# A change to a kernel

A Trainium2 kernel in raw Bass. Each change is traced through the code before it is run; then its result is given, and at the end why.

## The inputs

From the reference program:

~~~python
D_MODEL = 1024
BATCH = 1
SEQ = 1024
DEPTH = 1
POOL_WINDOWS = (2, 4, 8, 16)
N_POOL_GROUPS = len(POOL_WINDOWS)
POOL_WIDTH = D_MODEL
POOL_GROUP = POOL_WIDTH // N_POOL_GROUPS
HEAD_DIM = 64
N_Q_HEADS = D_MODEL // HEAD_DIM
N_KV_HEADS = 2
GQA_GROUP = N_Q_HEADS // N_KV_HEADS
WINDOW = 128
BLOCK = 128
ROPE_DIM = HEAD_DIM // 4
ROPE_THETA = 500000.0
Q_WIDTH = N_Q_HEADS * HEAD_DIM
KV_WIDTH = N_KV_HEADS * HEAD_DIM
D_FF = 2816
CONV_WIDTH = 3
EPS = 1e-6
IN_WIDTH = POOL_WIDTH + Q_WIDTH + 2 * KV_WIDTH + 2 * D_MODEL
DEPTH_2 = 2
CTX_LEN = 256
GRID_W = 64
Q_BLOCK = 128
ROPE_THETA_2 = 10000.0
NORM_EPS = 1e-6
N_MIXERS = 2
GQA_HEADS = 16
GQA_KV_HEADS = 4
GQA_GROUP_2 = GQA_HEADS // GQA_KV_HEADS
GQA_HEAD_DIM = 64
GQA_WIDTH = GQA_HEADS * GQA_HEAD_DIM
GQA_KV_WIDTH = GQA_KV_HEADS * GQA_HEAD_DIM
GQA_IN_COLS = 2 * GQA_KV_WIDTH + 2 * GQA_WIDTH
GQA_CTX_COLS = 2 * GQA_KV_WIDTH
MLA_HEADS = 16
MLA_NOPE = 64
MLA_ROPE = 32
MLA_V = 64
MLA_Q_LORA = 384
def setup_inputs(seed=0):
    out = dict(first_inputs(seed))
    for name, value in second_inputs(seed + 1).items():
        if name != "x":
            out[name + "_2"] = value
    return out
def setup_inputs(seed=0):
    import zlib
    import numpy as np
    out = dict(_drawn_inputs(seed))
    spreads = {}
    factors = {'b_gate': 2.956,
     'q_norm': 8.0,
     'k_norm': 8.0,
     'sinks': 8.0,
     'conv_b': 4.179,
     'ctx_2': 8.0,
     'c_ctx_2': 4.734,
     'l0_b_mod_2': 8.0,
     'l0_norm_2': 8.0,
     'l0_q_norm_2': 8.0,
     'l0_k_norm_2': 8.0,
     'l1_b_mod_2': 8.0,
     'l1_norm_2': 8.0,
     'l1_kv_a_norm_2': 8.0,
     'l1_q_a_norm_2': 8.0,
     'l1_w_q_b_2': 5.495,
     'l1_q_norm_2': 8.0,
     'l1_k_nope_norm_2': 8.0,
     'l1_k_rope_norm_2': 8.0}
    for name, (base, spread) in spreads.items():
        noise = np.random.default_rng([zlib.crc32(name.encode()), seed]).standard_normal(out[name].shape)
        drawn = base * np.exp(spread * noise) if base else spread * noise
        out[name] = __import__('jax').numpy.asarray(drawn.astype(out[name].dtype))
    for name, factor in factors.items():
        out[name] = (out[name] * factor).astype(out[name].dtype)
    return out
~~~

## The kernel

This version passes the check below. Parts that the changes do not touch are left out, as marked.

~~~python
from contextlib import ExitStack
import numpy as np
import concourse.bass as bass
from concourse import mybir
F32 = mybir.dt.float32
R32 = mybir.dt.float32r
I32 = mybir.dt.int32
ALU = mybir.AluOpType
ACT = mybir.ActivationFunctionType
AX = mybir.AxisListType
P = 128
D = 1024
KT = D // P
S = 1024
CTX = 256
N = S + CTX
C = 512
DFF = 2816
FT = DFF // P
# ... lines 20 to 22 left out
PAD = 16
MASKED = -1e30
LN_EXP = "natural_log_exp_and_others"
CHUNKS_X = [(0, C), (C, C)]
CHUNKS_ALL = [(0, C), (C, C), (S, CTX)]
# ... lines 28 to 34 left out
VEC_AT = {}
# ... lines 36 to 58 left out
    def __init__(self, spec, p0, u0):
        self.name, self.array, self.first, self.panels, self.cols, upp = spec
        self.units_of = {"kv": [2, 8], "l0_v": [10, 0], "l1_a": [2, 2, 2, 3, 3, 3], "l1_knv": [0] * 4, "l1_qg": [4, 2] * 8}.get(self.name) or [upp] * self.panels
        self.upp = upp
        self.p0, self.u0 = p0, u0
        self.units = sum(self.units_of)
# ... lines 65 to 76 left out
def mixed_program(nc, A, out):
    ctx = ExitStack()
    with ctx:
        def sem(name):
            return ctx.enter_context(nc.semaphore(name))
        def dram(name, shape):
            return nc.dram_tensor(name, shape, F32, kind="Internal").ap()
        class Scope:
            def __init__(self):
                self.stack = ExitStack()
            def sb(self, name, shape, dt=F32, side="left"):
                return self.stack.enter_context(nc.sbuf_tensor(name, shape, dt, side=side))
# ... lines 89 to 95 left out
        MOD = base.sb("MOD", [P, 48, 2])
        MOD_A = [base.sb(f"MOD_A{l}", [P, KT, 2]) for l in range(2)]
        ident = base.sb("ident", [P, P], R32)
        ident_f = base.sb("ident_f", [P, P])
        ones = base.sb("ones", [P, P], R32)
        blocks = base.sb("blocks", [P, P], R32)
        zero = base.sb("zero", [P, 1])
        PBX = ctx.enter_context(nc.psum_tensor("PBX", [P, 3 * C], F32))
        PB = [PBX[:, b * C:b * C + C] for b in range(3)]
        PMX = ctx.enter_context(nc.psum_tensor("PMX", [P, 3 * C], F32))
        PD = [ctx.enter_context(nc.psum_tensor(f"PD{b}", [P, C], F32)) for b in range(2)]
# ... lines 107 to 125 left out
        def end_phase(eng, name, wait=True):
# ... lines 127 to 130 left out
        def wait_phase(eng, k, on_pe=True):
# ... lines 132 to 134 left out
        def pairs(eng, count, body, peel=False):
# ... lines 136 to 181 left out
        def split_stream(pool, st, norm=None):
# ... lines 183 to 199 left out
        def ring_sp(sp, st, beside=None):
# ... lines 201 to 211 left out
        def project(pe, st, chunks, HH, HL, banks, kt=KT, ready=None, beside=None, first=None, sums=None, tail=None):
# ... lines 213 to 274 left out
        def add_residual(dve, st, chunks, banks, gate=None, beside=None, to=None):
# ... lines 276 to 352 left out
            def __init__(self, name, scope, chunks, gain, shift, HH, HL, src, first=0, kt=KT, dim=D, ring=4):
                self.RING = ring
                self.src, self.first, self.kt, self.dim = src, first, kt, dim
                self.chunks, self.gain, self.shift, self.HH, self.HL = chunks, gain, shift, HH, HL
                self.SQ = [scope.sb(f"{name}_sq{b}", [P, C]) for b in range(self.RING)]
                self.T = [scope.sb(f"{name}_t{b}", [P, C]) for b in range(2)]
                self.RS = [scope.sb(f"{name}_rs{b}", [P, C]) for b in range(2)]
                self.sq, self.acc, self.rs, self.t, self.hi, self.lo = norm_sems
                self.j0, self.c0 = norms_before
                norms_before[0] += len(chunks) * kt
                norms_before[1] += len(chunks)
# ... lines 364 to 432 left out
            def __init__(self, st, chunks, gain, shift, T):
                self.st, self.chunks, self.gain, self.shift = st, chunks, gain, shift
                self.order = [2, 0, 1] if len(chunks) > st.upp else list(range(len(chunks)))
                self.nch = len(chunks)
                self.T = T
                self.sq, self.acc, self.sum, self.rs, self.t, self.hi, self.lo = ahead_sems
                self.j0, self.c0, self.a0 = ahead_before
                ahead_before[0] += KT * len(chunks)
                ahead_before[1] += len(chunks)
                ahead_before[2] += KT * len(chunks) + 1
# ... lines 443 to 520 left out
        HH = h1.sb("h1_hi", [P, KT, S], R32, "right")
        HL = h1.sb("h1_lo", [P, KT, S], R32, "right")
# ... lines 523 to 534 left out
        UP, SA, SB = [pool_scope.sb(f"pool_{x}", [P, PAD + S]) for x in ("u", "sa", "sb")]
# ... lines 536 to 619 left out
            def __init__(self, name, scope):
                def two(what, dt=F32):
                    return [scope.sb(f"{name}_{what}{b}", [P, C], dt) for b in range(2)]
                self.ZG, self.SQ, self.RS = two("zg"), two("sq"), two("rs")
                self.QH, self.QL = two("qh", R32), two("ql", R32)
                self.ZS, self.T1 = scope.sb(f"{name}_zs", [P, C]), scope.sb(f"{name}_t1", [P, C])
# ... lines 626 to 628 left out
            def __init__(self, units, bufs, rows, dim, gain, sums, tables, mask, evacuated=None):
                self.evacuated = unit_evac if evacuated is None else evacuated
                self.b, self.rows, self.dim, self.gain, self.sums = bufs, rows, dim, gain, sums
                self.tables, self.mask = tables, mask
                self.links = 6 if tables else 2
                (self.sq, self.mean, self.rs, self.link, self.split, *self.stored) = head_sems
                self.j0, self.l0 = heads_before
                heads_before[0] += units
                heads_before[1] += units * self.links
# ... lines 638 to 686 left out
        def body_units(st, chunks, per_panel=1):
            return [(s, m, c, o, n) for s in range(2) for m in range(per_panel) for c, (o, n) in enumerate(chunks)]
        def lagged(eng, st, U, begin, finish, finish_first=False, after=None):
# ... lines 690 to 701 left out
        def heads_act(act, hd, st, chunks, banks, per_panel=1):
# ... lines 703 to 711 left out
        def heads_dve(dve, hd, st, chunks, per_panel=1):
# ... lines 713 to 722 left out
        def heads_pe(pe, hd, st, chunks, banks, HH, HL, kt=KT, per_panel=1, width=P, ready=None):
# ... lines 724 to 739 left out
        def heads_sp(sp, hd, st, chunks, stores, per_panel=1):
# ... lines 741 to 752 left out
            def __init__(self, name, scope, width):
                self.width = width
                self.VH = [scope.sb(f"{name}_hi{b}", [P, width], R32) for b in range(2)]
                self.VL = [scope.sb(f"{name}_lo{b}", [P, width], R32) for b in range(2)]
                self.hi, self.stored = sem(f"{name}_hi"), [sem(f"{name}_stored{b}") for b in range(2)]
# ... lines 758 to 877 left out
        B = P
# ... lines 879 to 908 left out
        X = x_scope.sb("X", [P, KT, N], side="right")
# ... lines 910 to 1017 left out
            def bcast(K):
                pe.wait_ge(a1["diag"], K + 1)
                if K:
                    pe.wait_ge(a1["row"], K)
                pe.matmul(swa_BC, ones[:, :], swa_D[K % 2][:, :, :], start=True, stop=True).then_inc(a1["bcast"], 1)
# ... lines 1023 to 1114 left out
            def probs(K):
                m = 2 * B if K % 8 < 7 else B
                act.wait_ge(a1["scores"], K + 1)
                if K >= 2:
                    act.wait_ge(a1["lo"], K - 1)
                s = swa_S[K % 2][:, :].rearrange("p (h s) -> p h s", h=2)[:, :, 0:m]
                act.activation(swa_PF[K % 2][:, :, 0:m], s, ACT.Exp, scale=sc).then_inc(a1["exp"], 1)
                if K >= 3:
                    act.wait_ge(a1["pv"], K - 2)
                act.wait_ge(a1["exp"], K + 1)
                act.activation(swa_PH[K % 4][:, :, 0:m], swa_PF[K % 2][:, :, 0:m], ACT.Copy).then_inc(a1["hi"], 1)
            def rden(f):
                act.wait_ge(a1["den"], f + 1)
                if f:
                    act.wait_ge(a1["fin"], f)
                act.activation(swa_RD[0:64], swa_DN[64:128], ACT.Ln).then_inc(a1["rden"], 1)
                act.wait_ge(a1["rden"], 2 * f + 1)
                act.activation(swa_RD[0:64], swa_RD[0:64], ACT.Exp, scale=-1.0).then_inc(a1["rden"], 1)
# ... lines 1133 to 1179 left out
        def swa_dve(dve):
# ... lines 1181 to 1189 left out
            def evac(m):
# ... lines 1191 to 1193 left out
                if m >= 2:
                    before, was_attn, _ = gate_kind(m - 2)
# ... lines 1196 to 1201 left out
            def gated(m):
                p, _, c = gate_kind(m)
# ... lines 1204 to 1206 left out
            def maxima(K):
                p, t = K // 8, K % 8
                m = B if t == 0 else 2 * B
                dve.wait_ge(a1["max"], K + 1)
                mx = swa_MX.rearrange("p (h s) -> p h s", h=2)[:, :, 0:m]
                dve.tensor_reduce(swa_M[K % 2][:, :], mx, AX.X, ALU.max, negate=True).then_inc(a1["masked"], 1)
                dve.wait_ge(a1["masked"], K + 1)
                dve.tensor_tensor(swa_M[K % 2][:, :], swa_M[K % 2][:, :], swa_NS[:, 2 * p:2 * p + 2], ALU.min)\
                   .then_inc(a1["mlink"], 1)
                dve.wait_ge(a1["mlink"], K + 1)
                if K >= 2:
                    dve.wait_ge(a1["bcast"], K - 1)
                dve.tensor_tensor(swa_D[K % 2][:, :, :], ident_f[:, :].unsqueeze(1).to_broadcast([P, 2, B]),
                                  swa_M[K % 2][:, :].unsqueeze(2).to_broadcast([P, 2, B]), ALU.mult).then_inc(a1["diag"], 1)
# ... lines 1221 to 1225 left out
            def final(f):
# ... lines 1227 to 1234 left out
                T = swa_T[:, :, :].rearrange("p t s -> p (t s)")
# ... lines 1236 to 1239 left out
                dve.tensor_tensor(MIX[:, p, tok], MIX[:, p, tok], T, ALU.add).then_inc(a1["fin"], 1)
# ... lines 1241 to 1287 left out
        class MixSplit:
            def __init__(self, name, scope, src, n):
                self.src, self.n = src, n
                self.H = scope.sb(f"{name}_hi", [P, KT, n], R32)
                self.L = scope.sb(f"{name}_lo", [P, KT, n], R32)
                self.hi, self.lo = sem(f"{name}_hi_done"), sem(f"{name}_lo_done")
# ... lines 1294 to 1355 left out
        def ffn_pe(pe):
            for g, (f0, nf) in enumerate(FFN_GROUPS):
                project(pe, STREAM[f"up{g}"], CHUNKS_X, FH, FL, 4, ready=norm2.ready(pe) if g == 0 else None,
                        first="together" if g == 0 else None, sums=lambda c: norm2.pe_sum(pe, c))
# ... lines 1360 to 1362 left out
        def ffn_act(act):
            act.wait_ge(conv_pad, 2)
            for g, (f0, nf) in enumerate(FFN_GROUPS):
                st = STREAM[f"up{g}"]
                act.wait_ge(unit_evac, EVAC_CREDIT + st.u0)
                with act.Fori(0, nf) as i:
                    for u in range(4):
# ... lines 1370 to 1373 left out
                        act.activation(CU[s][:, 2 + c * C:2 + c * C + C], BANK[u], ACT.Copy).then_inc(unit_evac, 1)
# ... lines 1375 to 1378 left out
        def ffn_dve(dve):
            for s in range(2):
                dve.memset(CU[s][:, 0:2], 0.0).then_inc(conv_pad, 1)
            dve.sem_inc(conv_step, CR_CONV)
            dve.sem_inc(hidden, CR_HID)
            for g, (f0, nf) in enumerate(FFN_GROUPS):
                st = STREAM[f"up{g}"]
                with dve.Fori(0, nf) as i:
                    for s in range(2):
                        dve.wait_ge(unit_evac, i * 4 + (EVAC_CREDIT + st.u0 + 2 * s + 2))
                        dve.wait_ge(hidden, i * 3 + (3 * f0 + CR_HID))
                        at, col = VEC_AT["conv_w"], s * FT + f0
# ... lines 1391 to 1393 left out
                        dve.tensor_scalar(y, CU[s][:, 2:2 + S], w(2), VEC[:, bass.ds(i + (VEC_AT["conv_b"] + col), 1)],
                                          ALU.mult, ALU.add).then_inc(conv_step, 1)
                        for j in (1, 0):
                            dve.wait_ge(conv_step, i * 6 + (6 * f0 + CR_CONV + 3 * s + 2 - j))
                            dve.scalar_tensor_tensor(out=y, in0=CU[s][:, j:j + S], scalar=w(j), in1=y,
                                                     op0=ALU.mult, op1=ALU.add).then_inc(conv_step, 1)
# ... lines 1400 to 1402 left out
                    dve.tensor_tensor(h, CY[0][:, :], CY[1][:, :], ALU.mult).then_inc(hidden, 1)
                    dve.wait_ge(hidden, i * 3 + (3 * f0 + CR_HID + 1))
                    dve.tensor_tensor(CY[1][:, :], CY[0][:, :], CY[1][:, :], ALU.mult).then_inc(hidden, 1)
# ... lines 1406 to 1412 left out
        class SiluGates:
            def __init__(self, name, scope, st, chunks, banks):
                self.st, self.chunks, self.banks = st, chunks, banks
                self.U = 2 * len(chunks)
                self.before = st.first // 2 * 16
                self.G = [scope.sb(f"{name}{u}", [P, C]) for u in range(self.U)]
                self.stored = gate_stored
# ... lines 1420 to 1426 left out
            def act(self, act):
                if not self.before:
                    for u in range(self.U):
                        act.sem_inc(self.stored[u], 16)
                with act.Fori(0, self.st.panels // 2) as i:
                    for u in range(self.U):
# ... lines 1433 to 1435 left out
                        act.activation(self.G[u][:, 0:n], BANK[u % self.banks][:, 0:n], ACT.Silu).then_inc(unit_evac, 1)
            def sp(self, sp):
                def body(i, last):
                    load_next(sp, self.st, i, last)
                    for u in range(self.U):
                        s, c = divmod(u, len(self.chunks))
                        o, n = self.chunks[c]
                        sp.wait_ge(unit_evac, i * self.U + (EVAC_CREDIT + self.st.u0 + u + 1))
                        sp.dma_start(gate_d[bass.ds(i * 2 + (self.st.first + s), 1), :, o:o + n].rearrange("o p n -> (o p) n"),
                                     self.G[u][:, 0:n]).then_inc(self.stored[u], 16)
# ... lines 1446 to 1521 stand in the diff
                k %= self.SB
                mine = self.dve_lo(k)
                count = sum(1 for x in range(k + 1) if self.dve_lo(x) == mine)
                n = self.n_dve if mine else self.n_pool
                eng.wait_ge(self.lo_dve if mine else self.lo_pool, i * n + (b * n + count))
            def load_kv(self, sp, q, kv_row):
                K, V = self.K[q], self.V[q]
                kh, kl = kh_d[bass.ds(kv_row, 64), :], kl_d[bass.ds(kv_row, 64), :]
                if self.mla:
                    parts = [(K[0][0:64, :], kh), (K[1][0:64, :], kl)]
                else:
                    parts = [(K[0][0:64, :], kh), (K[0][64:128, :], kl), (K[1][0:64, :], kh)]
# ... lines 1534 to 1537 left out
            def load_q(self, sp, q, h):
                Q, r = self.Q[q], self.dim
                qh, ql = qh_d[bass.ds(h * r, r), 0:self.nq], ql_d[bass.ds(h * r, r), 0:self.nq]
                parts = [(Q[0][0:r, :], qh), (Q[1][0:r, :], ql)] + ([] if self.mla else [(Q[0][64:128, :], qh)])
# ... lines 1542 to 1546 left out
            def const_dve(self, dve, q):
                dve.memset(self.V[q][0][:, :, 64:128].bitcast(F32), 1.0).then_inc(self.const[q], 1)
                dve.memset(self.V[q][1][:, :, 64:128].bitcast(F32), 0.0).then_inc(self.const[q], 1)
                dve.memset(self.K[q][0 if self.mla else 1][self.row:self.row + 1, :].bitcast(F32), 1.0)\
                   .then_inc(self.const[q], 1)
            def sp(self, sp, beside=None):
                if self.mla:
                    self.const_sp(sp, 1)
# ... lines 1555 to 1679 stand in the diff
                def body(i, last):
                    for k in range(self.SB):
                        if not self.dve_lo(k):
# ... lines 1683 to 1705 stand in the diff
                    x = q * NC + c
# ... lines 1707 to 1731 stand in the diff
        LH = lay0.sb("l0_hi", [P, KT, N], R32)
        LL = lay0.sb("l0_lo", [P, KT, N], R32)
        l0norm.into(LH, LL)
        TAB0 = [lay0.sb(f"l0_table{t}", [P, N]) for t in range(2)]
        tmp = Scope()
        gates0 = SiluGates("l0_gate1", tmp, STREAM["l0_g1"], CHUNKS_ALL, 6)
        tmp.close()
        tables_loaded = sem("tables_loaded")
        tmp = Scope()
# ... lines 1741 to 1745 left out
        tmp = Scope()
# ... lines 1747 to 1773 left out
        NT = N // P
# ... lines 1775 to 1777 left out
        def l0v_pe(pe):
# ... lines 1779 to 1781 left out
            for t in range(NT):
                unit_begin(pe, st.u0 + t, 4)
                tok = slice(t * P, (t + 1) * P)
                for k in range(KT):
                    w = slice(k % 4 * 256, k % 4 * 256 + 256)
# ... lines 1787 to 1789 left out
        def l0v_act(act):
            values0.act(act, STREAM["l0_v"], 1, NT, 0, 4)
        def l0v_dve(dve):
            values0.dve(dve, STREAM["l0_v"], 1, NT, 0, 4)
# ... lines 1794 to 1800 stand in the diff
        mod_w0 = [tmp.sb(f"mod_w0{s}", [P, 1024])[:, :] for s in range(2)]
        cond_s0 = [tmp.sb(f"cond_s0{j}", [P, 1024])[:, :] for j in range(2)]
        split_l0 = MixSplit("mix_l0", tmp, MIX0, N)
        tmp.close()
# ... lines 1805 to 1836 left out
        QAH, QAL = [lora.sb(f"qa_{x}", [P, 3, S], R32) for x in ("hi", "lo")]
# ... lines 1838 to 1855 left out
        tmp = Scope()
        norm_qa = Norm("norm_qa", tmp, CHUNKS_X, lambda k, c: vec("l1_qa_gain", k), no_shift, QAH, QAL, RAW, 0, 3, 3 * P, 2)
        tmp.close()
        tmp = Scope()
# ... lines 1860 to 1863 left out
        tmp = Scope()
# ... lines 1865 to 1876 left out
        mla_first = head_buffers("mla", early1, 0, "mla", S, "right")
# ... lines 1878 to 1991 left out
        def knv_pe(pe):
# ... lines 1993 to 2009 left out
            def key(j):
# ... lines 2011 to 2019 left out
                for k in range(2):
                    at = m * 2 * P + k * P
# ... lines 2022 to 2042 left out
        def knv_act(act):
# ... lines 2044 to 2053 left out
            def scale(j):
# ... lines 2055 to 2146 left out
        def qg_sp(sp):
# ... lines 2148 to 2150 left out
            def body(i, last):
# ... lines 2152 to 2162 left out
                for u in range(4):
                    m, c = divmod(u, 2)
                    o, n = CHUNKS_X[c]
                    at = i * 192 + m * 96
# ... lines 2167 to 2176 left out
        def qg_pe(pe):
# ... lines 2178 to 2181 left out
            def body(i, last):
                def head(u):
# ... lines 2184 to 2188 left out
                    for k in range(3):
                        at = m * 288 + k * 96
# ... lines 2191 to 2234 left out
        def qg_act(act):
            st = STREAM["l1_qg"]
            for c in range(2):
                act.sem_inc(g1_stored[c], 16)
# ... lines 2239 to 2253 left out
        def qg_dve(dve):
            st = STREAM["l1_qg"]
            mla.const_dve(dve, 0)
            def body(i, last):
                for u in range(4):
                    o, n = CHUNKS_X[u % 2]
                    heads_ql.dve_finish(dve, i * 6 + (EVAC_CREDIT + st.u0 + u + 1), i * 4 + u, u % 2, o, n, i * 2 + u // 2)
                    if u >= 2 and not last:
                        split_lo(dve, st, u - 2, i * 2 + u, (576, 1024)[u - 2])
            pairs(dve, 8, body)
        X2 = lat.sb("X2", [P, KT, S], side="right")
# ... lines 2265 to 2271 stand in the diff
        tmp.close()
        mix_last.close()
        def unpark_sp(sp):
            for k in range(KT):
                sp.dma_start(X2[:, k, :], x_d[k]).then_inc(x_unparked, 16)
        out_stored = sem("out_stored")
        def l1_gate(n, c):
            return MOD[:, :, 0:1][:, bass.ds(n + 40, 1), :].rearrange("p o n -> p (o n)")
# ... lines 2280 to 2293 left out
        def _(sp):
# ... lines 2295 to 2338 left out
        def _(act):
# ... lines 2340 to 2381 left out
        def _(dve):
# ... lines 2383 to 2428 left out
        def _(pe):
# ... lines 2430 to 2468 left out
        def _(pool):
# ... lines 2470 to 2489 left out
def _panels(w, width, kt=None):
# ... lines 2491 to 2496 left out
def _axial(rot):
    axis = rot // 2
    inv = np.power(np.float32(10000.0), -np.arange(0, axis, 2, dtype=np.float32) / np.float32(axis)).astype(np.float32)
    row = np.repeat(np.arange(S // 64, dtype=np.float32), 64)
# ... lines 2501 to 2504 left out
    ones, zeros = np.ones((rot, CTX)), np.zeros((rot, CTX))
# ... lines 2506 to 2602 left out
~~~

## The check

Each version is built for the chip and then run in the instruction-level simulator with its race detector on. The run must end, and the outputs must be finite and agree with the reference within bounds. A version can fail by a data race, a semaphore race, a deadlock, NaN or inf, wrong values, a read of memory that it has not written, or a refusal by the build. The simulator fills memory that was never written with NaN and refuses most reads of bytes that still belong to an earlier tile.

## Change 1, to the kernel above

~~~diff
--- before.py
+++ after.py
@@ -1446,76 +1446,86 @@
                 pairs(sp, self.st.panels // 2, body)
                 for u in range(self.U):
                     sp.wait_ge(self.stored[u], self.before + 16 * (self.st.panels // 2 + 1))
-        CR_PV2, CR_SC, CR_B, CR_E, CR_ROW2, CR_R, CR_N, CR_FIN2 = 4, 1, 2, 2, 1, 1, 2, 1
+        CR_SC, CR_N, CR_FIN2 = 1, 3, 1
         def head_buffers(name, scope, q, layout, nq, side="left"):
             kr, qr = ((97, 96), (97, 96)) if layout == "mla" else ((P, 65), (P, 65))
             return ([scope.sb(f"{name}_k{a}{q}", [kr[a], N], R32, side) for a in range(2)],
                     [scope.sb(f"{name}_q{a}{q}", [qr[a], nq], R32, side) for a in range(2)],
                     [scope.sb(f"{name}_v{a}{q}", [P, N // P, P], R32, side) for a in range(2)])
         class Attention:
-            LAG = 3
-            def __init__(self, name, scope, chunks, keys, scale, layout, mix, first):
+            LAG = 4
+            def __init__(self, name, scope, chunks, keys, scale, layout, mix, first, ring):
                 self.name, self.chunks, self.keys, self.scale, self.mix = name, chunks, keys, scale, mix
                 self.mla = layout == "mla"
                 self.row = 96 if self.mla else 64
                 self.K, self.Q, self.V = zip(first, head_buffers(name, scope, 1, layout, chunks[-1][0] + chunks[-1][1]))
                 self.G = scope.sb(f"{name}_gate", [P, chunks[-1][0] + chunks[-1][1]])
-                self.PF = [scope.sb(f"{name}_pf{b}", [P, C]) for b in range(4)]
-                self.PH = [scope.sb(f"{name}_ph{b}", [P, C], R32) for b in range(4)]
-                self.PL = [scope.sb(f"{name}_pl{b}", [P, C], R32) for b in range(4)]
-                self.D = [scope.sb(f"{name}_d{b}", [P, 4, P], R32) for b in range(2)]
-                self.M = [scope.sb(f"{name}_m{b}", [P, 4]) for b in range(2)]
+                self.PF = [scope.sb(f"{name}_pf{b}", [P, C]) for b in range(ring)]
+                self.PH = [scope.sb(f"{name}_ph{b}", [P, C], R32) for b in range(ring)]
+                self.PL = [scope.sb(f"{name}_pl{b}", [P, C], R32) for b in range(ring)]
+                self.M = scope.sb(f"{name}_m", [P, 4, 3])
+                self.NEG = scope.sb(f"{name}_neg", [P, 4, 32])
                 self.dim = 96 if self.mla else 64
                 self.nq = chunks[-1][0] + chunks[-1][1]
                 self.load_inc = 16 * (6 if self.mla else 8)
                 self.const_n = 3 + (32 if self.mla else 0)
                 self.const = [sem(f"{name}_const{q}") for q in range(2)]
-                self.RD = scope.sb(f"{name}_rd", [64, C])
+                self.RD = scope.sb(f"{name}_rd", [P, C])
                 self.T = scope.sb(f"{name}_t", [P, C])
                 self.loaded = [sem(f"{name}_loaded{q}") for q in range(2)]
                 self.gate_loaded = sem(f"{name}_gate_loaded")
-                (self.max, self.red, self.diag, self.bcast, self.row_done, self.scores, self.exp, self.hi,
+                (self.max, self.red, self.neg, self.turned, self.row_done, self.scores, self.exp, self.hi,
                  self.lo_pool, self.lo_dve, self.pv, self.rden, self.norm, self.fin) = [sem(f"{name}_{x}") for x in (
-                     "max", "red", "diag", "bcast", "row", "scores", "exp", "hi", "lo_pool", "lo_dve", "pv",
+                     "max", "red", "neg", "turned", "row", "scores", "exp", "hi", "lo_pool", "lo_dve", "pv",
                      "rden", "norm", "fin")]
-                self.S = [PB[0], PB[1]]
-                self.BC = PB[2]
-                self.O = [PD[0], PD[1]]
-                self.steps = [(q, c, t, x == 0, x == len(keys[c]) - 1) for q in range(2) for c in range(len(chunks))
-                              for x, t in enumerate(keys[c])]
+                self.S = [PB[0], PB[1], PB[2]] + [PMX[:, 2 * C:3 * C]] * self.mla
+                self.NS, self.NP = len(self.S), len(self.PF)
+                self.O = [PD[0], PD[1], PMX[:, 2 * C:3 * C]][:len(chunks)]
+                self.MX = [PMX[:, 0:C], PMX[:, C:2 * C]]
+                self.groups = [[(t,) for t in keys[c]] if len(keys[c]) > 2 else [tuple(keys[c])]
+                               for c in range(len(chunks))]
+                self.steps = [(q, c, g, x == 0, x == len(self.groups[c]) - 1) for q in range(2)
+                              for c in range(len(chunks)) for x, g in enumerate(self.groups[c])]
                 self.SB = len(self.steps)
                 self.NC = len(chunks)
+                def tile(steps, at, t):
+                    return [(steps[p], at, t, p) for p in range(3)]
                 if self.mla:
-                    plan = [(2 * t, "max", (0, 1), t) for t in range(4)] + [(8, "bcast", (0, 1), 0)]
-                    plan += [(10 + 2 * t, "max", (1, 0), t) for t in range(4)] + [(18, "bcast", (1, 0), 0)]
+                    plan = [u for t in range(1, 4) for u in tile((2 * t - 2, 2 * t - 1, 2 * t - 1), (0, 1), t)]
+                    plan += [u for t in range(4) for u in tile((10 + 2 * t, 11 + 2 * t, 11 + 2 * t), (1, 0), t)]
+                    plan += tile((18, 19, 19), (1, 1), 0)
                 else:
-                    plan = [(2 * t, "max", (0, 1), t) for t in range(4)] + [(8, "bcast", (0, 1), 0)]
-                    plan += [(8 + 2 * t, "max", (0, 2), t) for t in range(2)] + [(12, "bcast", (0, 2), 0)]
-                    plan += [(12 + 2 * t, "max", (1, 0), t) for t in range(4)] + [(21, "bcast", (1, 0), 0)]
+                    plan = [u for t in range(1, 4) for u in tile((2 * t - 2, 2 * t - 1, 2 * t - 1), (0, 1), t)]
+                    plan += [(7 + t, (0, 2), t, 0) for t in range(2)]
+                    plan += [u for t in range(4) for u in tile((11 + 2 * t, 12 + 2 * t, 12 + 2 * t), (1, 0), t)]
+                    plan += tile((19, 20, 20), (1, 1), 0)
                 self.plan = plan
-                self.NT = sum(1 for p in plan if p[1] == "max")
+                self.NU = len(plan)
+                self.FIRST = 15
                 self.dve_lo = lambda k: k % (self.SB // 2) % 10 in (3, 8)
                 self.n_dve = sum(1 for k in range(self.SB) if self.dve_lo(k))
                 self.n_pool = self.SB - self.n_dve
             def tasks(self, k, last):
                 q, kk = divmod(k, self.SB // 2)
-                res, n_tile, n_group = [], 0, 0
-                for step, kind, (dh, c), t in self.plan:
+                res = []
+                for n, (step, (dh, c), t, part) in enumerate(self.plan):
                     if step == kk and not (last and q == 1 and dh):
-                        res.append((kind, (q + dh) % 2, c, t, 1 + q * self.NC + n_group, 4 + q * self.NT + n_tile, dh + q == 2))
-                    if kind == "max":
-                        n_tile += 1
-                    else:
-                        n_group += 1
+                        group = (q + dh) * self.NC + c
+                        res.append(((q + dh) % 2, c, t, part, group, self.FIRST + q * self.NU + n, dh + q == 2))
                 return res
-            def run(self, eng, step, finish):
-                for k in range(self.LAG):
+            def part_keys(self, c, part):
+                lo, hi = self.keys[c][0] * P, (self.keys[c][-1] + 1) * P
+                return lo + part * C, min(lo + part * C + C, hi)
+            def last_part(self, c, t, part):
+                return t == self.chunks[c][1] // P - 1 and self.part_keys(c, part)[1] == (self.keys[c][-1] + 1) * P
+            def run(self, eng, step, finish, lag=LAG):
+                for k in range(lag):
                     step(0, k, False)
                 def body(i, last):
-                    for k in range(self.LAG, self.SB + self.LAG):
+                    for k in range(lag, self.SB + lag):
                         if k < self.SB or not last:
                             step(i + k // self.SB, k % self.SB, last)
-                        finish(i, k - self.LAG)
+                        finish(i, k - lag)
                 pairs(eng, HEADS // 2, body)
             def wait_lo(self, eng, i, k):
                 b = 0 if k < 0 else 1
@@ -1555,125 +1565,103 @@
                 def kv_row(i, odd):
                     return i * 128 + 64 * odd if self.mla else ((i + odd // 2) >> 1) * 64
                 def body(i, last):
-                    sp.wait_ge(self.pv, i * self.SB + CR_PV2)
+                    sp.wait_ge(self.pv, i * self.SB + self.NP)
                     self.load_kv(sp, 1, kv_row(i, 1))
                     self.load_q(sp, 1, i * 2 + 1)
                     sp.wait_ge(self.fin, i * (2 * self.NC) + CR_FIN2)
                     sp.dma_start(self.G[:, :], gate_d[bass.ds(i, 1), :, 0:self.nq].rearrange("o p n -> (o p) n"))\
                       .then_inc(self.gate_loaded, 16)
                     if not last:
-                        sp.wait_ge(self.pv, i * self.SB + (CR_PV2 + self.SB // 2))
+                        sp.wait_ge(self.pv, i * self.SB + (self.NP + self.SB // 2))
                         self.load_kv(sp, 0, kv_row(i + 1, 0))
                         self.load_q(sp, 0, i * 2 + 2)
                     if beside is not None and isinstance(i, int) and i == 0:
                         beside()
                 pairs(sp, HEADS // 2, body, peel=beside is not None)
             def pe(self, pe):
-                pe.sem_inc(self.pv, CR_PV2)
+                pe.sem_inc(self.pv, self.NP)
                 pe.sem_inc(self.scores, CR_SC)
-                pe.sem_inc(self.bcast, CR_B)
                 pe.wait_ge(self.const[0], self.const_n)
                 SB, NC = self.SB, self.NC
                 mr = self.dim if self.mla else P
-                def maxima(i, q, c, t, tile, first_of_head, head, MX=PMX, free=CR_R):
-                    if first_of_head and q == 1:
+                def maxima(i, q, c, t, part, unit, new_head, head, MX=self.MX):
+                    if new_head and q == 1:
                         pe.wait_ge(self.const[1], self.const_n)
-                    if first_of_head:
+                    if new_head:
                         pe.wait_ge(self.loaded[q], head * self.load_inc + self.load_inc)
-                    pe.wait_ge(self.red, i * (2 * self.NT) + (tile + free))
+                    if unit >= len(MX):
+                        pe.wait_ge(self.red, i * (2 * self.NU) + (unit - len(MX) + 1))
                     o = self.chunks[c][0] + t * P
-                    kt = self.keys[c]
-                    lo_, hi_ = kt[0] * P, (kt[-1] + 1) * P
-                    for s in range(lo_, hi_, C):
-                        e = min(s + C, hi_)
-                        mm = pe.matmul(MX[:, s - lo_:e - lo_], self.Q[q][0][0:mr, o:o + P], self.K[q][0][0:mr, s:e],
-                                       start=True, stop=True)
-                    mm.then_inc(self.max, 1)
-                def bcast(i, c, g):
-                    n = self.chunks[c][1]
-                    pe.wait_ge(self.diag, i * (2 * NC) + (g + 1))
-                    pe.wait_ge(self.row_done, i * (2 * NC) + (g + CR_ROW2))
-                    pe.matmul(self.BC[:, 0:n], ones[:, :], self.D[g % 2][:, 0:n // P, :], start=True, stop=True)\
-                      .then_inc(self.bcast, 1)
+                    lo, hi = self.part_keys(c, part)
+                    pe.matmul(MX[unit % len(MX)][:, 0:hi - lo], self.Q[q][0][0:mr, o:o + P], self.K[q][0][0:mr, lo:hi],
+                              start=True, stop=True).then_inc(self.max, 1)
                 def scores(i, k):
-                    q, c, t, first, _ = self.steps[k]
+                    q, c, tiles, first, _ = self.steps[k]
                     o, n = self.chunks[c]
                     if first:
-                        pe.wait_ge(self.row_done, i * (2 * NC) + (q * NC + c + CR_ROW2 + 1))
-                    pe.wait_ge(self.exp, i * SB + (k - 2 + CR_E + 1))
-                    s = self.S[k % 2][:, 0:n]
-                    keys = slice(t * P, (t + 1) * P)
+                        pe.wait_ge(self.row_done, i * (2 * NC) + (q * NC + c + 1))
+                    pe.wait_ge(self.exp, i * SB + (k + 1))
                     K, Q = self.K[q], self.Q[q]
-                    if self.mla:
-                        pe.matmul(s, K[0][0:97, keys], Q[0][0:97, o:o + n], start=True, stop=False)
-                        pe.matmul(s, K[0][0:96, keys], Q[1][:, o:o + n], start=False, stop=False)
-                        mm = pe.matmul(s, K[1][:, keys], Q[0][0:96, o:o + n], start=False, stop=True)
-                    else:
-                        pe.matmul(s, K[0][:, keys], Q[0][:, o:o + n], start=True, stop=False)
-                        mm = pe.matmul(s, K[1][:, keys], Q[1][:, o:o + n], start=False, stop=True)
+                    for j, t in enumerate(tiles):
+                        s = self.S[k % self.NS][:, j * n:j * n + n]
+                        keys = slice(t * P, (t + 1) * P)
+                        if self.mla:
+                            pe.matmul(s, K[0][0:97, keys], Q[0][0:97, o:o + n], start=True, stop=False)
+                            pe.matmul(s, K[0][0:96, keys], Q[1][:, o:o + n], start=False, stop=False)
+                            mm = pe.matmul(s, K[1][:, keys], Q[0][0:96, o:o + n], start=False, stop=True)
+                        else:
+                            pe.matmul(s, K[0][:, keys], Q[0][:, o:o + n], start=True, stop=False)
+                            mm = pe.matmul(s, K[1][:, keys], Q[1][0:65, o:o + n], start=False, stop=True)
                     mm.then_inc(self.scores, 1)
                 def values(i, k):
-                    q, c, t, first, last_ = self.steps[k]
+                    q, c, tiles, first, last_ = self.steps[k]
                     n = self.chunks[c][1]
                     self.wait_lo(pe, i, k)
                     if first:
-                        pe.wait_ge(self.norm, i * (2 * NC) + (q * NC + c - 2 + CR_N + 1))
-                    o = self.O[(q * NC + c) % 2][:, 0:n]
-                    ph, pl = self.PH[k % 4][:, 0:n], self.PL[k % 4][:, 0:n]
-                    pe.matmul(o, self.V[q][0][:, t, :], ph, start=first, stop=False)
-                    pe.matmul(o, self.V[q][1][:, t, :], ph, start=False, stop=False)
-                    pe.matmul(o, self.V[q][0][:, t, :], pl, start=False, stop=last_).then_inc(self.pv, 1)
+                        pe.wait_ge(self.norm, i * (2 * NC) + (q * NC + c - NC + CR_N + 1))
+                    o = self.O[c][:, 0:n]
+                    for j, t in enumerate(tiles):
+                        ph, pl = [X[k % self.NP][:, j * n:j * n + n] for X in (self.PH, self.PL)]
+                        pe.matmul(o, self.V[q][0][:, t, :], ph, start=first and j == 0, stop=False)
+                        pe.matmul(o, self.V[q][1][:, t, :], ph, start=False, stop=False)
+                        mm = pe.matmul(o, self.V[q][0][:, t, :], pl, start=False, stop=last_ and j == len(tiles) - 1)
+                    mm.then_inc(self.pv, 1)
                 for t in range(4):
-                    maxima(0, 0, 0, t, t, t == 0, 0, (PMX, PBX)[t % 2], CR_R - min(t, 1))
-                bcast(0, 0, 0)
+                    for p in range(3):
+                        maxima(0, 0, 0, t, p, 3 * t + p, t == 0 and p == 0, 0, self.MX + self.S)
+                for p in range(3):
+                    maxima(0, 0, 1, 0, p, 12 + p, False, 0)
                 def step(i, k, last):
-                    for kind, q, c, t, g, tile, over in self.tasks(k, last):
-                        if kind == "max":
-                            maxima(i, q, c, t, tile, c == 0 and t == 0, i + 1 if over else i)
-                        else:
-                            bcast(i, c, g)
+                    for q, c, t, part, group, unit, over in self.tasks(k, last):
+                        maxima(i, q, c, t, part, unit, c == 0 and t == 0 and part == 0, i + 1 if over else i)
                     scores(i, k)
                 self.run(pe, step, values)
             def act(self, act):
-                act.sem_inc(self.exp, CR_E)
-                act.sem_inc(self.row_done, CR_ROW2)
+                act.sem_inc(self.exp, self.NS)
                 act.preload_act_table_set(LN_EXP)
                 SB, NC = self.SB, self.NC
-                def row(i, q, c, g):
-                    o, n = self.chunks[c]
-                    r = self.row
-                    dst = self.Q[q][0 if self.mla else 1][r:r + 1, o:o + n]
-                    act.wait_ge(self.bcast, i * (2 * NC) + (g + CR_B + 1))
-                    act.activation(dst, self.BC[r:r + 1, 0:n], ACT.Copy).then_inc(self.row_done, 1)
                 def probs(i, k):
-                    n = self.chunks[self.steps[k][1]][1]
                     act.wait_ge(self.scores, i * SB + (k + CR_SC + 1))
-                    self.wait_lo(act, i, k - 4)
-                    act.activation(self.PF[k % 4][:, 0:n], self.S[k % 2][:, 0:n], ACT.Exp, scale=self.scale)\
+                    self.wait_lo(act, i, k - self.NP)
+                    act.activation(self.PF[k % self.NP][:, :], self.S[k % self.NS][:, :], ACT.Exp, scale=self.scale)\
                        .then_inc(self.exp, 1)
-                    act.wait_ge(self.pv, i * SB + (k - 4 + CR_PV2 + 1))
-                    act.wait_ge(self.exp, i * SB + (k + CR_E + 1))
-                    act.activation(self.PH[k % 4][:, 0:n], self.PF[k % 4][:, 0:n], ACT.Copy).then_inc(self.hi, 1)
+                    act.wait_ge(self.pv, i * SB + (k + 1))
+                    act.wait_ge(self.exp, i * SB + (k + self.NS + 1))
+                    act.activation(self.PH[k % self.NP][:, :], self.PF[k % self.NP][:, :], ACT.Copy).then_inc(self.hi, 1)
                 def rden(i, k):
                     q, c = self.steps[k][:2]
                     n = self.chunks[c][1]
                     x = q * NC + c
-                    act.wait_ge(self.pv, i * SB + (k + CR_PV2 + 1))
-                    act.wait_ge(self.norm, i * (2 * NC) + (x + CR_N))
-                    act.activation(self.RD[:, 0:n], self.O[x % 2][64:128, 0:n], ACT.Ln).then_inc(self.rden, 1)
+                    rd = self.RD[64 * (x % 2):64 * (x % 2) + 64, 0:n]
+                    act.wait_ge(self.pv, i * SB + (k + self.NP + 1))
+                    act.wait_ge(self.norm, i * (2 * NC) + (x - 2 + CR_N + 1))
+                    act.activation(rd, self.O[c][64:128, 0:n], ACT.Ln).then_inc(self.rden, 1)
                     act.wait_ge(self.rden, i * (4 * NC) + (2 * x + 1))
-                    act.activation(self.RD[:, 0:n], self.RD[:, 0:n], ACT.Exp, scale=-1.0).then_inc(self.rden, 1)
-                row(0, 0, 0, 0)
-                def step(i, k, last):
-                    for kind, q, c, t, g, tile, over in self.tasks(k, last):
-                        if kind == "bcast":
-                            row(i, q, c, g)
-                    probs(i, k)
-                self.run(act, step, lambda i, k: rden(i, k) if self.steps[k][4] else None)
+                    act.activation(rd, rd, ACT.Exp, scale=-1.0).then_inc(self.rden, 1)
+                self.run(act, lambda i, k, last: probs(i, k), lambda i, k: rden(i, k) if self.steps[k][4] else None)
             def low(self, eng, i, k):
-                n = self.chunks[self.steps[k][1]][1]
                 eng.wait_ge(self.hi, i * self.SB + (k + 1))
-                eng.tensor_tensor(self.PL[k % 4][:, 0:n], self.PF[k % 4][:, 0:n], self.PH[k % 4][:, 0:n].bitcast(F32),
+                eng.tensor_tensor(self.PL[k % self.NP][:, :], self.PF[k % self.NP][:, :], self.PH[k % self.NP][:, :].bitcast(F32),
                                   ALU.subtract).then_inc(self.lo_dve if self.dve_lo(k) else self.lo_pool, 1)
             def pool(self, pool):
                 pool.sem_inc(self.lo_pool, self.n_pool)
@@ -1683,23 +1671,30 @@
                             self.low(pool, i, k)
                 pairs(pool, HEADS // 2, body)
             def dve(self, dve):
-                SB, NC, R = self.SB, self.NC, 2 * self.NT
+                SB, NC, R = self.SB, self.NC, 2 * self.NU
                 dve.sem_inc(self.lo_dve, self.n_dve)
-                dve.sem_inc(self.red, CR_R)
                 dve.sem_inc(self.norm, CR_N)
                 dve.sem_inc(self.fin, CR_FIN2)
-                def maxima(i, c, t, g, tile, MX=PMX):
-                    w = len(self.keys[c]) * P
-                    dve.wait_ge(self.max, i * R + (tile + 1))
-                    dve.tensor_reduce(self.M[g % 2][:, t:t + 1], MX[:, 0:w], AX.X, ALU.max, negate=True)\
-                       .then_inc(self.red, 1)
-                def diag(i, c, g, tile):
-                    m = self.chunks[c][1] // P
-                    dve.wait_ge(self.red, i * R + (tile + CR_R + 1))
-                    dve.wait_ge(self.bcast, i * (2 * NC) + (g - 2 + CR_B + 1))
-                    dve.tensor_tensor(self.D[g % 2][:, 0:m, :], ident_f[:, :].unsqueeze(1).to_broadcast([P, m, P]),
-                                      self.M[g % 2][:, 0:m].unsqueeze(2).to_broadcast([P, m, P]), ALU.mult)\
-                       .then_inc(self.diag, 1)
+                dve.memset(self.NEG[:, :, :], 0.0).then_inc(self.neg, 1)
+                def maxima(i, c, t, part, g, unit, MX=self.MX):
+                    lo, hi = self.part_keys(c, part)
+                    dve.wait_ge(self.max, i * R + (unit + 1))
+                    dve.tensor_reduce(self.M[:, t, part:part + 1], MX[unit % len(MX)][:, 0:hi - lo], AX.X, ALU.max)                       .then_inc(self.red, 1)
+                def row(i, q, c, g, unit):
+                    o, n = self.chunks[c]
+                    m = n // P
+                    r = self.row
+                    M, NEG, ROW = self.M, self.NEG, self.T
+                    dve.wait_ge(self.red, i * R + (unit + 1))
+                    dve.wait_ge(self.neg, 1)
+                    parts = 1 if len(self.keys[c]) == 2 else 3
+                    dve.tensor_reduce(NEG[:, 0:m, 0], M[:, 0:m, 0:parts], AX.X, ALU.max, negate=True).then_inc(self.neg, 1)
+                    dve.wait_ge(self.neg, i * (2 * NC) + (g + 2))
+                    blocks = ROW[r:r + 32, 0:n].rearrange("r (t b p) -> r t b p", t=m, p=32)
+                    for b in range(4):
+                        dve.transpose(blocks[:, :, b, :], NEG[32 * b:32 * b + 32, 0:m, :]).then_inc(self.turned, 1)
+                    dve.wait_ge(self.turned, i * (8 * NC) + 4 * (g + 1))
+                    dve.tensor_copy(self.Q[q][0 if self.mla else 1][r:r + 1, o:o + n], ROW[r:r + 1, 0:n])                       .then_inc(self.row_done, 1)
                 def final(i, k):
                     q, c = self.steps[k][:2]
                     o, n = self.chunks[c]
@@ -1707,25 +1702,27 @@
                     h = slice(64 * q, 64 * q + 64)
                     dve.wait_ge(self.rden, i * (4 * NC) + (2 * x + 2))
                     dve.wait_ge(self.fin, i * (2 * NC) + (x + CR_FIN2))
-                    dve.tensor_tensor(self.T[h, 0:n], self.O[x % 2][0:64, 0:n], self.RD[:, 0:n], ALU.mult)\
+                    dve.tensor_tensor(self.T[h, 0:n], self.O[c][0:64, 0:n], self.RD[64 * (x % 2):64 * (x % 2) + 64, 0:n], ALU.mult)\
                        .then_inc(self.norm, 1)
                     dve.wait_ge(self.norm, i * (2 * NC) + (x + CR_N + 1))
                     dve.wait_ge(self.gate_loaded, i * 16 + 16)
                     m = self.mix[h, bass.ds(i, 1), o:o + n].rearrange("p o n -> p (o n)")
                     dve.tensor_tensor(m, self.T[h, 0:n], self.G[h, o:o + n], ALU.mult).then_inc(self.fin, 1)
                 for t in range(4):
-                    maxima(0, 0, t, 0, t, (PMX, PBX)[t % 2])
-                diag(0, 0, 0, 3)
+                    for p in range(3):
+                        maxima(0, 0, t, p, 0, 3 * t + p, self.MX + self.S)
+                row(0, 0, 0, 0, 11)
+                for p in range(3):
+                    maxima(0, 1, 0, p, 1, 12 + p)
                 self.const_dve(dve, 1)
                 def step(i, k, last):
-                    for kind, q, c, t, g, tile, over in self.tasks(k, last):
-                        if kind == "max":
-                            maxima(i, c, t, g, tile)
-                            if t == self.chunks[c][1] // P - 1:
-                                diag(i, c, g, tile)
+                    for q, c, t, part, g, unit, over in self.tasks(k, last):
+                        maxima(i, c, t, part, g, unit)
+                        if self.last_part(c, t, part):
+                            row(i, q, c, g, unit)
                     if k and self.dve_lo(k - 1):
                         self.low(dve, i, k - 1)
-                self.run(dve, step, lambda i, k: final(i, k) if self.steps[k][4] else None)
+                self.run(dve, step, lambda i, k: final(i, k) if self.steps[k][4] else None, lag=self.LAG + 2)
         early0 = Scope()
         gqa_first = head_buffers("gqa", early0, 0, "gqa", N)
         lay0 = Scope()
@@ -1794,7 +1791,7 @@
         mix0 = Scope()
         MIX0 = mix0.sb("MIX0", [P, KT, N], side="right")
         tmp = Scope()
-        gqa = Attention("gqa", tmp, CHUNKS_ALL, (range(NT), range(NT), range(S // P, NT)), 64 ** -0.5, "gqa", MIX0, gqa_first)
+        gqa = Attention("gqa", tmp, CHUNKS_ALL, (range(NT), range(NT), range(S // P, NT)), 64 ** -0.5, "gqa", MIX0, gqa_first, 6)
         tmp.close()
         early0.close()
         tmp = Scope()
@@ -2265,7 +2262,7 @@
         mix_last = Scope()
         MIX1 = mix_last.sb("MIX1", [P, KT, S])
         tmp = Scope()
-        mla = Attention("mla", tmp, CHUNKS_X, (range(NT), range(NT)), 96 ** -0.5, "mla", MIX1, mla_first)
+        mla = Attention("mla", tmp, CHUNKS_X, (range(NT), range(NT)), 96 ** -0.5, "mla", MIX1, mla_first, 5)
         tmp.close()
         tmp = Scope()
         split_l1 = MixSplit("mix_l1", tmp, MIX1, S)
~~~

### Trace

1. Hunks in order.
- Credits: `CR_SC, CR_N, CR_FIN2 = 1, 3, 1`; the PV2, B, E, ROW2 and R credits go.
- `Attention`: `LAG` goes 3 to 4. P rings are 6 (gqa) or 5 (mla). `D` is replaced by `M [P,4,3]` and `NEG [P,4,32]`. `RD` becomes 128 partitions. Semaphores `diag` and `bcast` become `neg` and `turned`.
- PSUM: S is PB0-2, plus PMX bank 2 for mla. O is PD0, PD1, plus PMX bank 2 for gqa. MX is PMX banks 0 and 1.
- Plan: maxima are cut into three key parts. `run` gets a `lag` argument.
- `sp` and `pe`: new wait values, no broadcast matmul, and paired key tiles for the context chunk.
- `act`: no row copy, full-width exp, and two halves of RD.
- `dve`: part maxima, a 32x32 transpose through `self.T`, the row copy into Q, and lag 6.
- Constructors pass 6 and 5.

2. Do the rings close over an iteration? For gqa the groups are 10+10+1 per head, so SB=42, and 42%3=0, 42%6=0. For mla SB=40, and 40%4=0, 40%5=0. `k % self.NS` and `k % self.NP` therefore continue correctly into the next iteration.

3. Exp credit is NS. Scores k waits `exp >= i*SB+k+1`, which is NS+(k-NS+1), so exp k-NS has read its bank. The hi copy waits `pv >= k+1`, so values k-NP are done. It also waits `exp >= k+NS+1`, its own source. PF reuse waits `wait_lo(act, i, k - self.NP)`; a negative k maps to the previous iteration with `b=0`, inside the initial credit.

4. Unit numbers. The prologue uses units 0-14. mla plan: 9+12+3=24 units. gqa: 9+2+12+3=26. `FIRST=15`, and each iteration adds 2*NU, which is even, so bank parity holds. In steady state unit u waits `red >= u-1`, meaning unit u-2 has been reduced. In the gqa prologue, with five banks, unit 10 sits in MX[0] and unit 11 in MX[1]. Unit 12 waits red 11 and unit 13 waits red 12. With six banks in mla, the last holders of MX[0] and MX[1] are units 6 and 7, earlier still.

5. Can scores 0 overwrite a prologue maximum in an S bank? Its `row_done >= 1` follows `row(0,0,0,0,11)`, which waits `red >= 12`. All twelve have been read.

6. `last_part`: for keys 0-9, part 2 covers 1024:1280 and is the end. For context keys 8-9, part 0 covers 1024:1280 and t=1 is last. Row deadlines in gqa are step 5 for k=10, step 8 for k=20, step 18 for k=21. In mla they are 5 and 17 for k=10 and k=20. Each precedes its consumer.

7. Row arithmetic. `neg` waits g+2: one memset and g+1 reductions. `turned` waits 4(g+1), and 8*NC per iteration matches 2*NC groups of four. For the carried head, group=(q+dh)*NC+c reaches 2*NC, the next iteration's number. The M read is complete by the `neg` wait before later maxima rewrite M, and the NEG reads by the `turned` wait. For c=2 only M column 0 is read, as written.

8. Transpose layout: input `[32,m,32]` from partitions 32b, output on partitions 64-95 (gqa) or 96-127 (mla). NEG columns 1-31 are zero from the memset. Row r then holds t*128+b*32+p, the query order. Blocks of 32x32 SBUF to SBUF are what the Trainium skill's "VectorE: DVE Perf Modes" allows. Whether the builder accepts the 3-D form is not decided by the printed lines. The fp32r rounding formerly made in D now falls in the copy, so accuracy is comparable.

9. Who else uses T? `final` with q=1 writes T[64:128] and reads it in the `fin` product. Transposes overwrite T[64:96] or T[96:128]. In gqa the q=1 final for k=30 runs at loop 36 and a row at 39. In mla these are 35 and 37. A finished `norm` wait orders the earlier T write. Nothing waits for that final's `fin` before the transpose. In the other direction, at loop 45 (mla) the copy reads T row 96, and the following final writes T[64:128] without waiting for `row_done`.

10. Does this leave a hazard? These are writes after reads on one VectorE queue, with no value needed across them. The VectorE page describes strict ordering in which the next op is held until the pipe empties. Its warning is that this does not make read-after-write safe. Here every read-after-write has `norm`, `turned`, `neg` or `red`. The passing code has `wait_ge(self.fin, ...)` before a T write and a `hidden` wait before overwriting CY[1]. Both look like pure write-after-read waits, so a detector that requires them stays possible. This remains open as the principal risk.

11. Q row overwrite: the new head's row in the other Q buffer comes after maxima that waited `loaded`, and SP loads after `pv` has passed all values of the old head. Old scores cannot still be reading. Maxima read other rows or the other Q tensor.

12. O and RD. Values x waits `norm >= x-NC+4`; with credit 3 this is final x-NC, matching `O[c]`. `rden` waits x+2, meaning final x-2, matching RD parity; 2*NC is even. Final reads O from PSUM and RD from SBUF, so its different start partitions do not make two SBUF inputs. T and G share `h`.

13. Paired context tiles fill columns 0:256 and 256:512, so full-width exp reads no stale half. The second `start=True` in that bank comes after the first product finished, and clears bits rather than data. In O, only j=0 of the first step starts and only the last j stops.

14. Deadlock. DVE loop k finalises k-6, needing ACT loop k-2 and PE scores k-2, whose maxima DVE has already reduced. PE values k-4 needs DVE low k-4, issued at DVE step k-3. The DVE low cases 3, 8, 13, 18 each have a next step. In the loop, PE `red` waits name only units two back. SP waits NP and NP+SB/2 name completed heads. No cycle appears.

15. Space: gqa grows 12 KiB for rings, less 4 KiB for D, plus about 0.5 KiB. mla grows about 2.5 KiB. The total cannot be formed from the printed lines. The printed gqa items (60 KiB of K/Q/V, 5 gate, 36 rings, 4 RD and T, 40 MIX0) come to about 145 KiB, which leaves room for unseen ones.

16. Weighing: counts, banks and row timing close. The riskiest new access is T as both transpose scratch and final product. Its producer-consumer edges are closed by `dve.wait_ge(self.turned, ...)` and `norm`, and only same-queue write-after-read remains. A pass is the more likely forecast, with a data race as the main alternative and a build refusal of the transpose next.

Verdict before the run: it passes the check (chance of passing: 62 in 100).

### Result

The version failed with a data race.

~~~text
RaceCondition: Single-core race (core 0)
WRITE(gqa_t) without proper synchronization with prior op READ(gqa_t) which is DVE instruction #1460, but this WRITE is only synchronized with DVE instructions through #1459.
Prior Instruction I-10046 : DVE TensorCopy wait:S[gqa_turned]>=R[DVE_tmp_10043] out=[dt.float32r@gqa_q10_set+82432:[[1280, 1], [1, 512]]] in=[dt.float32@gqa_t_set+32768:[[512, 1], [1, 512]]]  update:S[gqa_row]++1
Current Instruction I-10051 : DVE TensorTensor wait:S[gqa_fin]>=R[DVE_tmp_9820] out=[dt.float32@gqa_t_set+32768:[[512, 64], [1, 256]]] in=[dt.float32@PMX_set+1024:[[1536, 64], [1, 256]], dt.float32@gqa_rd_set+32768:[[512, 64], [1, 256]]] op=AluOpType.mult  update:S[gqa_norm]++1
~~~

## Trying a fix

Step 9 found this, and step 10 kept it open. The prior READ, #1460, is the row copy out of `gqa_t` into `gqa_q10`; the WRITE is the 256-column q=1 `final` product. `turned` covers only through #1459, so `row` must also wait for its own `row_done`, in mla too.

~~~diff
--- before.py
+++ after.py
@@ -1696,4 +1696,5 @@
                     dve.wait_ge(self.turned, i * (8 * NC) + 4 * (g + 1))
                     dve.tensor_copy(self.Q[q][0 if self.mla else 1][r:r + 1, o:o + n], ROW[r:r + 1, 0:n])                       .then_inc(self.row_done, 1)
+                    dve.wait_ge(self.row_done, i * (2 * NC) + (g + 1))
                 def final(i, k):
                     q, c = self.steps[k][:2]
~~~

`row_done` starts without credit and gains one per group, so i * (2 * NC) + (g + 1) names exactly the copy just issued, carried heads included. Every later write of T then follows that read. The opposite direction holds, because transposes follow waits on `red` and `neg`, raised after earlier finals. No tile is added, and the copy needs nothing later on VectorE, so no deadlock appears. A hidden fault in the later mla phase or in the values is the remaining risk. Chance of passing: 80 in 100.

The patched version passed the check.

The run confirms that a wait on the copy's own `row_done` closes the race, and the check found no second fault in the gqa or mla phase; the patched version was not run on a chip. It cures the fault. It orders a little more than T needs: VectorE work that never touches T now waits for the copy as well. The try's "must also wait" is too strong: a wait in `final` before its write of T, on a count that covers the copy, would also give the edge. The transpose, the shared T and lag 6 all stay.

## Why change 1 failed

The deciding rule comes from the message: when one VectorE compute instruction reads bytes and a later one overwrites them without reading them itself, the write must be synchronised with that read even though both are on one engine. A wait satisfies it only if it covers the reader, through the reader's own increment, through that of a later VectorE instruction, or through a chain of waits that starts from one of these. The waits of `final` on `rden` and on an older `fin` do not depend on the copy.

Before the change T held only the product, and its `fin` wait covered the earlier readers. The row went through `D`, PSUM and a ScalarE copy, so it never touched T.

The Trainium skill's VectorE page reports stale data for a same-engine read-after-write, while this pair is a write-after-read. Whether it does harm on a chip is unclear, and it was not run there.

The trace in hindsight. Step 9 saw the shape of the fault in mla: "the copy reads T row 96, and the following final writes T[64:128] without waiting for `row_done`". For gqa it checked only k=30 and left out k=40 and k=41, finalised in loops 46 and 47. Loop 47 runs step 5 of the next iteration, with its row for chunk 1, and then the final of k=41, which is the reported pair.

Step 10 then left it as a possibility, resting on an op being held until the pipe empties. The same page says that an op that is not held starts earlier. By its model the gqa copy and the final agree in SBUF start quadrant 2 for first input and output, so those terms do not hold the final. The check asks for a wait or an explicit drain in any case, and the kernel's own `fin` wait before writing T showed that style.

Step 9's other worry, the transpose after a final's `fin` product, needed no wait of its own: the `red` and `neg` waits are on later VectorE instructions. The patched version passed with that direction unchanged. Step 16 ranked the missing edge below a pass.

To carry over. When a scratch tile gains a second use on one engine, list every read and the overwrite that follows it, the loop's wrap-around trips included, and require a wait that covers the reader, directly or through a later instruction, or an explicit drain between the two; queue order alone did not satisfy this checker.
